# A change to a kernel

A Trainium2 kernel in Tile. Each change is traced through the code before it is run; then its result is given, and at the end why.

## The inputs

From the reference program:

~~~python
D_MODEL = 1024
BATCH = 1
SEQ = 1024
DEPTH = 1
D_FF = 2816
ROPE_THETA = 10000.0
NORM_EPS = 1e-6
Q_BLOCK = 128
H_A = 8
Q_LORA = 384
KV_LORA = 256
D_NOPE = 64
D_ROPE_A = 32
D_V_A = 64
H_IDX = 8
D_IDX = 32
TOPK_MAX = 256
DIL_PAIRS = ((128, 1), (512, 4), (2048, 16))
N_GROUPS_B = 3
H_B = 4
D_HEAD_B = 64
N_MOD = 9
COLS = (Q_LORA, KV_LORA, D_ROPE_A, D_IDX, H_IDX, 3 * N_GROUPS_B * H_B * D_HEAD_B, 2 * D_MODEL)
D_IN = sum(COLS)
WIDTH_A = H_A * D_V_A
WIDTH_B = H_B * D_HEAD_B
kernel_name = "hybrid_dsa_dilated_macaron_block"
_drawn_inputs = setup_inputs
def setup_inputs(seed: int = 0) -> dict:
    key = jax.random.key(seed)
    ks = jax.random.split(key, 32)
    L, D = DEPTH, D_MODEL
    def nrm(k, shape, fan_in):
        return jax.random.normal(k, shape, jnp.float32) * (fan_in ** -0.5)
    def gain(k, shape):
        return 1.0 + 0.05 * jax.random.normal(k, shape, jnp.float32)
    x = jax.random.normal(ks[0], (BATCH, SEQ, D), jnp.float32)
    c = jax.random.normal(ks[1], (BATCH, D), jnp.float32)
    positions = (jax.random.randint(ks[2], (BATCH, 1), 0, 512, dtype=jnp.int32)
                 + jnp.arange(SEQ, dtype=jnp.int32)[None, :])
    return {
        "x": x,
        "c": c,
        "positions": positions,
        "w_mod": 0.5 * nrm(ks[3], (L, D, N_MOD * D), D),
        "b_mod": 0.01 * jax.random.normal(ks[4], (L, N_MOD * D), jnp.float32),
        "g_pre_ffn1": gain(ks[5], (L, D)),
        "w_gate1": nrm(ks[6], (L, D, D_FF), D),
        "w_up1": nrm(ks[7], (L, D, D_FF), D),
        "w_down1": nrm(ks[8], (L, D_FF, D), D_FF),
        "g_post_ffn1": gain(ks[9], (L, D)),
        "g_pre_mix": gain(ks[10], (L, D)),
        "w_in": nrm(ks[11], (L, D, D_IN), D),
        "g_cq": gain(ks[12], (L, Q_LORA)),
        "g_ckv": gain(ks[13], (L, KV_LORA)),
        "w_uq": nrm(ks[14], (L, Q_LORA, H_A, D_NOPE + D_ROPE_A), Q_LORA),
        "w_uk": nrm(ks[15], (L, KV_LORA, H_A, D_NOPE), KV_LORA),
        "w_uv": nrm(ks[16], (L, KV_LORA, H_A, D_V_A), KV_LORA),
        "w_iq": nrm(ks[17], (L, Q_LORA, H_IDX, D_IDX), Q_LORA),
        "w_up_a": nrm(ks[18], (L, WIDTH_A, D), WIDTH_A),
        "w_up_b": nrm(ks[19], (L, WIDTH_B, D), WIDTH_B),
        "w_o": nrm(ks[20], (L, D, D), D),
        "g_post_mix": gain(ks[21], (L, D)),
        "g_pre_ffn2": gain(ks[22], (L, D)),
        "w_gate2": nrm(ks[23], (L, D, D_FF), D),
        "w_up2": nrm(ks[24], (L, D, D_FF), D),
        "w_down2": nrm(ks[25], (L, D_FF, D), D_FF),
        "g_post_ffn2": gain(ks[26], (L, D)),
    }
def setup_inputs(seed=0):
    import zlib
    import numpy as np
    out = dict(_drawn_inputs(seed))
    spreads = {}
    factors = {'b_mod': 3.125,
     'g_pre_ffn1': 4.202,
     'g_post_ffn1': 5.709,
     'g_pre_mix': 2.928,
     'g_cq': 4.743,
     'g_ckv': 4.034,
     'g_post_mix': 3.76,
     'g_pre_ffn2': 5.512,
     'g_post_ffn2': 7.714}
    for name, (base, spread) in spreads.items():
        noise = np.random.default_rng([zlib.crc32(name.encode()), seed]).standard_normal(out[name].shape)
        drawn = base * np.exp(spread * noise) if base else spread * noise
        out[name] = __import__('jax').numpy.asarray(drawn.astype(out[name].dtype))
    for name, factor in factors.items():
        out[name] = (out[name] * factor).astype(out[name].dtype)
    return out
~~~

## The kernel

This version passes the check below. Parts that the changes do not touch are left out, as marked.

~~~python
import math
from itertools import cycle
from contextlib import ExitStack
import numpy as np
import concourse.bass as bass
import concourse.tile as tile
from concourse import mybir
from concourse._compat import with_exitstack
F32 = mybir.dt.float32
F32R = mybir.dt.float32r
BF = mybir.dt.bfloat16
I32 = mybir.dt.int32
F16 = mybir.dt.float16
AF = mybir.ActivationFunctionType
ALU = mybir.AluOpType
PSUM = bass.MemoryType.PSUM
DRAM = bass.MemoryType.DRAM
D = 1024
S = 1024
DFF = 2816
P = 128
EPS = 1e-6
NB = DFF // 256
LOOK = 3
EARLY = 5
NPT, NAP = 6, 6
NEG = -1.0e30
THETA = 10000.0
def f(t):
    return t.bitcast(F32)
class Layer:
    def __init__(self, ctx, tc, aps):
# ... lines 33 to 35 left out
        ep = lambda name, bufs=1, **k: ctx.enter_context(tc.tile_pool(name=name, bufs=bufs, **k))
# ... lines 37 to 39 left out
        self.ident = self.const.tile([P, P], F32, name="ident")
# ... lines 41 to 43 left out
        self.ones = self.const.tile([P, P], F32R, name="ones")
        self.onef = self.const.tile([P, P], F32, name="onef")
        nc.gpsimd.memset(self.onef, 1.0)
        nc.vector.tensor_copy(self.ones, self.onef)
        self.identr = self.const.tile([P, P], F32R, name="identr")
        nc.vector.tensor_copy(self.identr, self.ident)
        self.mo = "tr"
        self.zero = self.const.tile([P, 1], F32, name="zero")
        nc.gpsimd.memset(self.zero, 0.0)
        self.rows = self.dram.tile([9, D], F32, name="rows")
        self.x1 = self.dram.tile([S, D], F32, name="x1")
    def raw(self, shape, name, dt=F32):
        return self.rawp.tile(shape, dt, name=name, tag="raw")
    def bank(self, name, tag="tr"):
        if tag in self.turns:
            tag = next(self.turns[tag])
        return self.ps.tile([P, 512], F32, name=name, tag=tag, bufs=2 if tag in ("pj", "tr") else 1)
    def split(self, hi, lo, src):
        self.nc.scalar.copy(hi, src)
        self.nc.vector.tensor_sub(lo, src, f(hi))
    def psplit(self, hi, lo, src):
        self.nc.scalar.copy(hi, src)
        self.nc.gpsimd.tensor_tensor(lo, src, f(hi), op=ALU.subtract)
    def rsqrt(self, out, ss, n, inv_n, role="a", E=None):
        E = E or self.nc.gpsimd
        v, y, t = (self.const.tile([P, n], F32, name=f"rs_{k}", tag=f"rs_{role}{k}", bufs=3) for k in "vyt")
        E.tensor_scalar(v, ss, -0.5 * inv_n, -0.5 * EPS, op0=ALU.mult, op1=ALU.add)
        E.tensor_scalar(y.bitcast(I32), v.bitcast(I32), -0.5, float(0x5F375A86 - 2 ** 22 - 2 ** 30),
                        op0=ALU.mult, op1=ALU.add)
        for it in range(3):
            r = y if it < 2 else out
            if n == 1:
                E.tensor_scalar(t, y, y, v, op0=ALU.mult, op1=ALU.mult)
                E.tensor_scalar(r, t, 1.5, y, op0=ALU.add, op1=ALU.mult)
            else:
                E.tensor_mul(t, y, y)
                E.tensor_mul(t, t, v)
                E.tensor_scalar(t, t, 1.5, None, op0=ALU.add)
                E.tensor_mul(r, y, t)
    def mm3(self, out, ah, al, bh, bl, start, stop):
        mm = self.nc.tensor.matmul
        mm(out, ah, bh, start=start, stop=False)
        mm(out, al, bh, start=False, stop=False)
        mm(out, ah, bl, start=False, stop=stop)
    def new_hT(self, name):
        r = []
        for h in range(2):
            r.append((self.big.tile([P, 8, 512], F32R, name=f"{name}h{h}", tag="big"),
                      self.big.tile([P, 8, 512], F32R, name=f"{name}l{h}", tag="big")))
        return r
    def emit_hT(self, hT, half, srcs, sh, tags=("tr",), ds=range(8)):
        nc = self.nc
        hi, lo = hT[half]
        for d in ds:
            b = self.bank(f"tr{d}", tag=tags[d % len(tags)])
            for j in range(4):
                nc.tensor.transpose(b[:, j * P:(j + 1) * P], srcs[j][:, d * P:(d + 1) * P], self.ident)
            nc.scalar.activation(hi[:, d, :], b, AF.Identity, bias=sh[:, d:d + 1])
            nc.vector.scalar_tensor_tensor(lo[:, d, :], b, sh[:, d:d + 1], f(hi[:, d, :]),
                                           op0=ALU.add, op1=ALU.subtract)
    def start_mod(self, tmp):
        nc, i = self.nc, self.i
        vr, self.vc = tmp[0:32, 0:P], tmp[:, P:P + 32]
        self.scol = self.const.tile([P, 8], F32, name="scol")
# ... lines 108 to 116 left out
    def mod_first(self, q, a, sh, acc, pool):
        nc, i = self.nc, self.i
        for k in range(8):
            r = pool.tile([P, 2, 256], F32, name=f"wm{k}", tag="wm")
# ... lines 121 to 131 left out
        t = self.const.tile([P, 4], F32, name="mct")
# ... lines 133 to 136 left out
        nc.vector.tensor_tensor(a[:, sl], a[:, sl], vc[:, 2, sl], op=ALU.add)
    def mod_rest(self, tile_, rows, vs):
        nc, i = self.nc, self.i
        gains = {4: "g_pre_mix", 7: "g_pre_ffn2", 2: "g_post_ffn1", 5: "g_post_mix", 8: "g_post_ffn2"}
        for v in vs:
            for h in range(2):
                c0 = v * D + h * 512
                acc = tile_("macc", F32)
                for k in range(8):
                    r = tile_("wr", F32)
                    nc.sync.dma_start(r, i["w_mod"][0, k * P:(k + 1) * P, c0:c0 + 512])
                    if k == 4:
                        bt, gt = rows[0][0:1, :], rows[1][0:1, :]
                        nc.sync.dma_start(bt, i["b_mod"][0:1, c0:c0 + 512])
                        if v in gains:
                            nc.sync.dma_start(gt, i[gains[v]][0:1, h * 512:(h + 1) * 512])
                    if k == 0:
                        nc.vector.tensor_scalar(acc, r, self.scol[:, 0:1], None, op0=ALU.mult)
                    else:
                        nc.vector.scalar_tensor_tensor(acc, r, self.scol[:, k:k + 1], acc, op0=ALU.mult, op1=ALU.add)
                    if k == 7:
                        ah, al = tile_("mah", F32R), tile_("mal", F32R)
                        self.split(ah, al, acc)
                    yield
                b = self.bank("mo", tag=self.mo)
                nc.tensor.matmul(b, self.ones, ah, start=True, stop=False)
                nc.tensor.matmul(b, self.ones, al, start=False, stop=True)
                if v in (4, 7):
                    nc.vector.scalar_tensor_tensor(bt, b[0:1, :], 1.0, bt, op0=ALU.add, op1=ALU.add)
                    nc.vector.tensor_mul(bt, bt, gt)
                else:
                    nc.vector.tensor_add(bt, b[0:1, :], bt)
                    if v in gains:
                        nc.vector.scalar_tensor_tensor(bt, bt, 1.0 if v == 5 else 0.5, gt, op0=ALU.mult, op1=ALU.mult)
                nc.sync.dma_start(self.rows[v:v + 1, h * 512:(h + 1) * 512], bt)
                yield
    def mod_cols(self, op, a, sh):
        nc, i = self.nc, self.i
        cols = self.const.tile([P, 5, 8], F32, name="cols")
        col = lambda x: x.rearrange("(k p) -> p k", p=P)
        for j, src in enumerate((i["b_mod"][0, 6 * D:7 * D], i["b_mod"][0, 7 * D:8 * D], i["g_pre_ffn2"][0])):
            nc.sync.dma_start(cols[:, j], col(src))
        for v in (7, 6):
            for h in range(2):
                c0 = v * D + h * 512
                t = op.tile([P, 2, 512], F32, name="macc", tag="p1", bufs=1)
                acc = t[:, 0]
                for kk in range(4):
                    r = op.tile([P, 2, 512], F32, name="wr", tag="p0", bufs=3)
                    nc.sync.dma_start(r, i["w_mod"][0, kk * 256:(kk + 1) * 256, c0:c0 + 512]
                                      .rearrange("(k p) f -> p k f", p=P))
                    for k in range(2):
                        o = r[:, k] if kk + k else acc
                        nc.scalar.activation(o, r[:, k], AF.Copy, scale=self.scol[:, 2 * kk + k:2 * kk + k + 1])
                        if kk + k:
                            nc.gpsimd.tensor_tensor(acc, acc, o, op=ALU.add)
                    yield
                m = op.tile([P, 2, 512], F32R, name="mah", tag="p0", bufs=3)
                self.psplit(m[:, 0], m[:, 1], acc)
                yield
                b = self.bank("mo", tag="gg")
                for l in range(2):
                    nc.tensor.matmul(b, self.ones, m[:, l], start=l == 0, stop=l == 1)
                nc.scalar.copy(t[0:1, 1], b[0:1, :])
                nc.sync.dma_start(self.rows[v:v + 1, h * 512:(h + 1) * 512], t[0:1, 1])
                yield
            nc.sync.dma_start(cols[:, 10 - v], col(self.rows[v]))
        nc.vector.tensor_tensor(sh, cols[:, 4], cols[:, 0], op=ALU.add)
        nc.vector.scalar_tensor_tensor(a, cols[:, 3], 1.0, cols[:, 1], op0=ALU.add, op1=ALU.add)
        nc.vector.tensor_tensor(a, a, cols[:, 2], op=ALU.mult)
    def turn(self, ys, d, sh, a=None):
        b = self.bank(f"tr{d}")
        for j in range(4):
            self.nc.tensor.transpose(b[:, j * P:(j + 1) * P], ys[:, j, d * P:(d + 1) * P], self.ident)
        t = ys[:, :, d * P:(d + 1) * P]
        b = b.rearrange("p (j q) -> p j q", j=4)
        if a is None:
            self.nc.vector.tensor_scalar(t, b, sh[:, d:d + 1], None, op0=ALU.add)
        elif d % 2:
            self.nc.vector.tensor_scalar(t, b, a[:, d:d + 1], sh[:, d:d + 1], op0=ALU.mult, op1=ALU.add)
        else:
            self.nc.scalar.activation(t, b, AF.Identity, bias=sh[:, d:d + 1], scale=a[:, d:d + 1])
        return t
    def vsplit(self, v, k, src, split):
        v = v[:, :, k].rearrange("p l (j q) -> p l j q", j=4)
        split(v[:, 0], v[:, 1], src)
    def first_half(self, V, y0, ds, sh, a=None):
        for d in ds:
            t = self.turn(y0, d, sh, a)
            self.vsplit(V[d // 4], d % 4, t, self.psplit if a is not None and d % 2 else self.split)
    def second_half(self, V, ys, sh, new, a=None):
        nc = self.nc
        c = lambda h, d: ys[h][:, :, d * P:(d + 1) * P]
# ... lines 230 to 248 left out
    def gate_up(self, W, raws, pools, V, wg, wu, ad):
# ... lines 250 to 252 left out
        def load(b, dh):
            for m, w in enumerate((wg, wu)):
                r = full[b, m, dh] = next(raws).tile([P, 4, 256], F32, name=f"rw{m}{dh}", tag="raw")
                nc.sync.dma_start(r, w[0, dh * 512:(dh + 1) * 512, b * 256:(b + 1) * 256]
                                  .rearrange("(k p) f -> p k f", p=P))
        def prep(b, i):
            if b in early and i < 2:
                for m, w in enumerate((wg, wu)):
                    r = self.raw([P, 4, P], f"re{m}{i}")
                    nc.sync.dma_start(r, w[0, i * 512:(i + 1) * 512, b * 256:b * 256 + P]
                                      .rearrange("(k p) f -> p k f", p=P))
                    cut(b, i, m, r)
                return
            for dh in range(2):
                if (b, 0, dh) not in full:
                    load(b, dh)
            for m in range(2):
                a11, a21, a12, a22 = (q(full[b, m, dh], j) for dh in range(2) for j in range(2))
                if i == 2:
                    if b == 0 and "s0" in pools:
                        s1 = pools["s0"][m].rearrange("p (k f) -> p k f", k=4)
                    else:
                        s1 = pools["s"].tile([P, 4, P], F32, name=f"s1{m}", tag=f"s1{m}", bufs=1)
                    tiles[b, 9, m] = s1
                    nc.gpsimd.tensor_tensor(s1, a21, a22, op=ALU.add)
                    nc.gpsimd.tensor_tensor(a21, a11, a21, op=ALU.subtract)
                    nc.gpsimd.tensor_tensor(a11, s1, a11, op=ALU.subtract)
                    nc.gpsimd.tensor_tensor(a12, a12, a11, op=ALU.subtract)
                cut(b, i, m, tiles[b, 9, m] if i == 5 else (a11, a12, a11, a21, a22, None, a12)[i])
            if i in (3, 6) and b + 1 < NB and b + 1 not in early:
                load(b + 1, i // 6)
        def cut(b, i, m, src):
            hi, lo = var[b, i, m] = [W.tile([P, 4, P], F32R, name=f"w{n}{m}", tag="w") for n in "hl"]
            (self.psplit if i == 5 or b in early and i == 0 else self.split)(hi, lo, src)
        def operands(b, i, x):
            out = lambda n, t: nc.sync.dma_start(ad[n, b], t)
            sub = lambda E, o, x, y: E.tensor_tensor(o, x, y, op=ALU.subtract)
            if i == 1:
                tiles[b, "21"] = x
                if b in early:
                    out(7, x[1])
                return
            if i != 1:
                tiles[b, {4: "22", 5: "12", 6: "11"}[i]] = x
                out({4: 1, 5: 2, 6: 0}[i], x[1])
            if i == 4:
                if b in early:
                    t = pools["p1"].tile([P, 2, 512], F32, name="p1", tag="p1", bufs=1)
                    nc.sync.dma_start(t[:, 1], ad[7, b])
                    tiles[b, "21"] = [t[:, 0], t[:, 1]]
                nc.gpsimd.tensor_tensor(x[0], tiles[b, "21"][1], x[1], op=ALU.add)
                out(3, x[0])
            if i == 6:
                (s1, _), (s3, a21), (s4, a12), (s2, a11) = (tiles[b, n] for n in ("22", "21", "12", "11"))
                sub(nc.gpsimd, s2, s1, a11)
                out(4, s2)
                sub(nc.vector, s3, a11, a21)
                out(5, s3)
                sub(nc.gpsimd, s4, a12, s2)
                out(6, s4)
        prepped = set()
        def opening(ks):
            for b in range(3):
# ... lines 316 to 323 left out
                if ks[-1] == 3:
                    t = pools["p0"].tile([P, 2, 512], F32, name="p0", tag="p0", bufs=3)
# ... lines 326 to 328 left out
        def steps(order, filler=None, ahead=()):
# ... lines 330 to 333 left out
            for s, (b, i) in enumerate(order):
# ... lines 335 to 338 left out
                for m in range(2):
# ... lines 340 to 344 left out
                    if m == 0 and i < 4:
                        if i == 0 and b in early and b > 2:
                            tiles[b, i] = [pools["x"].tile([P, 512], F32, name="px", tag="wr", bufs=4) for _ in range(2)]
                        else:
                            t = pools[f"p{i}"].tile([P, 2, 512], F32, name=f"p{i}", tag=f"p{i}", bufs=1 if i else 3)
# ... lines 350 to 364 left out
                if filler is not None and b > 2:
                    next(filler, None)
            for x in ahead:
                prep(*x)
                prepped.add(x)
        return steps
    def evac(self, junk, b, y, g, acc):
        self.nc.scalar.activation(junk, b, AF.Square, accum_out=acc)
        self.nc.vector.tensor_tensor(y, b, g, op=ALU.mult)
    def down(self, Ws, raws, wd, T, ad, y, G, junk, ss, post, nlate, filler=None):
# ... lines 375 to 379 left out
        C = lambda r, c, t: y[2 - r][:, t, dsl[c - 1]]
        sq = lambda r, c, t: ss[4 * (2 - r) + t][:, c - 1:c]
        add = lambda o, x, b, op=ALU.add: nc.vector.tensor_tensor(o, x, b, op=op)
        def normed(r, c, t, E):
            nc.scalar.activation(junk(), C(r, c, t), AF.Square, accum_out=sq(r, c, t))
            E.tensor_tensor(C(r, c, t), C(r, c, t), G[:, dsl[c - 1]], op=ALU.mult)
        def o1(b, t):
            nc.scalar.copy(C(1, 1, t), b)
        def o7(b, t):
            add(C(2, 1, t), C(1, 1, t), b)
        def o6(b, t):
            add(C(1, 2, t), C(1, 1, t), b)
            add(C(2, 1, t), C(2, 1, t), b)
        def o5(b, t):
            add(C(1, 2, t), C(1, 2, t), b)
            add(C(2, 2, t), C(2, 1, t), b)
            normed(2, 2, t, nc.vector)
        def o4(b, t):
            add(C(2, 1, t), C(2, 1, t), b, ALU.subtract)
            normed(2, 1, t, nc.vector)
        def o2(b, t):
            add(C(1, 1, t), C(1, 1, t), b)
            normed(1, 1, t, nc.vector)
        def o3(b, t):
            add(C(1, 2, t), C(1, 2, t), b)
            normed(1, 2, t, nc.vector)
# ... lines 406 to 408 left out
        bg = iter(())
        for n, (A, B, end) in enumerate(prods):
# ... lines 411 to 414 left out
            def mul(t, j, w, a):
                ts = slice(t * P, (t + 1) * P)
                self.mm3(bk[t], a[0][:, ts], a[1][:, ts], w[0], w[1], j == 0, j == NB - 1)
            def load(src, name, j, m):
                r = raws(n, j).tile([P, 2, 512], F32, name=name, tag="raw")
                nc.sync.dma_start(r[:, 0:m], src[:, j:j + m])
                return r
            for j in range(NB):
# ... lines 423 to 431 left out
                w, a = ([Ws(n, j).tile([P, 512], F32R, name=f"{m}{x}", tag="w") for x in "hl"] for m in "da")
# ... lines 433 to 452 left out
        for _ in post(1):
            pass
    def mixer_consts(self, pool):
        nc = self.nc
        tri = pool.tile([P, 256], BF, name="tri")
# ... lines 458 to 460 left out
        band = pool.tile([P, 384], BF, name="band")
# ... lines 462 to 467 left out
        res = pool.tile([P, 384], BF, name="res")
# ... lines 469 to 474 left out
    def rope_tables(self):
        nc = self.nc
        sh = [P, 16, 32]
# ... lines 478 to 489 left out
        nc.vector.tensor_tensor(r, pf.unsqueeze(2).to_broadcast(sh), inv.unsqueeze(1).to_broadcast(sh), op=ALU.mult)
# ... lines 491 to 507 left out
        self.csd = self.dram.tile([2, P, 8, 3, 32], F32, name="csd")
        for o in range(2):
            nc.scalar.activation(cs[o][:, :, 0, :], k[:, 8 * o:8 * o + 8], AF.Sin)
            nc.sync.dma_start(self.csd[o], cs[o])
    def rope(self, out1, out2, x1, x2, c, s, t, shape):
        nc = self.nc
        cb, sb = c.to_broadcast(shape), s.to_broadcast(shape)
        nc.vector.tensor_tensor(out1, x1, cb, op=ALU.mult)
        nc.vector.tensor_tensor(t[0], x2, sb, op=ALU.mult)
        nc.vector.tensor_tensor(out2, x2, cb, op=ALU.mult)
        nc.vector.tensor_tensor(t[1], x1, sb, op=ALU.mult)
        nc.vector.tensor_tensor(out1, out1, t[0], op=ALU.subtract)
        nc.vector.tensor_tensor(out2, out2, t[1], op=ALU.add)
    def load_w(self, W, src, n, name, rows=1024, per=None, split=None, rawp=None, hi=None):
# ... lines 522 to 525 left out
        for k0 in range(0, nk, per):
            m = min(per, nk - k0)
            r = (rawp or self.rawp).tile([P, m, n], F32, name=f"{name}r", tag="raw")
            nc.sync.dma_start(r, src[k0 * P:(k0 + m) * P, :].rearrange("(k p) f -> p k f", p=P))
            for j in range(m):
                hi = W.tile([P, n], F32R, name=f"{name}h", tag="w") if room is None else room[:, k0 + j]
                lo = W.tile([P, n], F32R, name=f"{name}l", tag="w")
# ... lines 533 to 536 left out
    def mixer_front(self, uT, second, W, cp, ce, mk, tb):
# ... lines 538 to 540 left out
        kiT = cp.tile([P, S], F32R, name="kiT")
        qn = [tb.tile([P, 8, P], F32, name=f"qn{j}") for j in range(2)]
        wi = cp.tile([P, 8, 8], F32, name="wi")
        rl2 = [tb.tile([P, 512], F32, name=f"rl{j}") for j in range(2)]
        cqh = [cp.tile([P, 3, 512], F32R, name=f"cqh{h}") for h in range(2)]
        cql = [cp.tile([P, 3, 512], F32R, name=f"cql{h}") for h in range(2)]
        self.ckvd = self.dram.tile([8, P, 4, P], F32, name="ckvd")
        gq = ce.tile([P, 384], F32, name="gq")
        nc.sync.dma_start(gq, i["g_cq"][0:1, :].broadcast_to([P, 384]))
        gk = ce.tile([P, 256], F32, name="gk")
        nc.sync.dma_start(gk, i["g_ckv"][0:1, :].broadcast_to([P, 256]))
        self.cs = tb.tile([P, 8, 2, 32], F32, name="cs")
        nc.sync.dma_start(self.cs, self.csd[0, :, :, 0:2, :])
        misc = ce.tile([P, 8, 72], F32, name="misc")
        ss = ce.tile([P, 16], F32, name="css")
        rs = ce.tile([P, 16], F32, name="crs")
        for part, (c0, n, nn, g) in enumerate(((0, 384, 384, gq), (384, 328, 256, gk))):
# ... lines 558 to 561 left out
            for t in range(8):
# ... lines 563 to 573 left out
                junk = ce.tile([P, 384], BF, name="cjunk", bufs=1)
# ... lines 575 to 619 left out
        self.krd = self.dram.tile([2, P, S], F32, name="krd")
# ... lines 621 to 631 left out
        for t in range(2, 8):
# ... lines 633 to 657 left out
            sct = idxp.tile([P, n], F32, name=f"isc{t}")
# ... lines 659 to 680 left out
        self.qd = self.dram.tile([2, 8, P, 8, P], F32, name="qd")
# ... lines 682 to 713 left out
    def topk(self, sc, pool, mask, off, bp):
        nc = self.nc
        A = [7, 4]
        order = [t for t in range(2, 8) if t not in A] + A
        nd = 6 - len(A)
        col = {t: j for j, t in enumerate(order)}
        dv, ac = slice(0, nd), slice(nd, 6)
        pb = pool.tile([P, 6], I32, name="pb")
        cand = pool.tile([P, 6], I32, name="cand")
        acc = pool.tile([P, 6], I32, name="acc")
        cnt = pool.tile([P, 6], F32, name="cnt")
        need = pool.tile([P, 6], F32, name="need")
        thr = pool.tile([P, 6], F32, name="thr")
        one = lambda x, t: x[:, col[t]:col[t] + 1]
        room = lambda t: mask[:, off[t]:off[t] + (t + 1) * P]
        def count(op, v, tiles):
            for t in tiles:
                nc.vector.tensor_scalar(mask[:, :(t + 1) * P], sc[t], 0.0 if v is None else one(f(v), t), 0.0,
                                        op0=op, op1=ALU.add, accum_out=one(cnt, t))
# ... lines 733 to 760 left out
        for t in range(2, 8):
            n = (t + 1) * P
            T = one(f(pb), t)
            e = room(t)
            s = self.rawp.tile([P, S], F16, name="scan", bufs=1)[:, :n]
# ... lines 766 to 770 left out
    def gates(self, uT, gp):
        nc, i = self.nc, self.i
        self.gd = self.dram.tile([16, P, S], F32, name="gd")
        gw = [gp.tile([P, 2, P], F32R, name=f"gw{j}") for j in range(8)]
        gr = [gp.tile([P, 2, P], F32, name=f"gr{j}") for j in range(4)]
        gt = [gp.tile([P, 512], F32, name=f"gt{j}") for j in range(2)]
# ... lines 777 to 790 left out
    def branch_b(self, uT, W, bp, last, gates, raws):
        nc, i = self.nc, self.i
        w_in = i["w_in"][0]
        self.bd = self.dram.tile([S, 3, 264], F32, name="bd")
        scale = 64 ** -0.5
        b2 = lambda name, dt=F32, bufs=3: bp.tile([P, 512], dt, name=name, tag=name, bufs=bufs)
        KH, KL = (bp.tile([P, 4, 3, P], F32R, name=n) for n in ("bKH", "bKL"))
        self.vd = self.dram.tile([2, 8, P, 512], F32, name="vd")
        st4 = lambda x, d, T: x[:, d, T // 2::4]
        for g in (0, None, 1, 2):
# ... lines 801 to 803 left out
            for k in range(8):
                src = w_in[k * P:(k + 1) * P, 712:3016].rearrange("p (j g e) -> p j g e", j=3, g=3)
                hi = W.tile([P, 512], F32R, name="wqh", tag="w")
                lo = W.tile([P, 512], F32R, name="wql", tag="w")
# ... lines 808 to 814 left out
                if g == 0:
                    v = W.tile([P, 2, 256], F32R, name="wv", tag="w")
# ... lines 817 to 825 left out
            if g is None:
                for T in range(8):
# ... lines 828 to 831 left out
                    V = self.rawp.tile([P, 2, 4, 2, 64], F32R, name="bW", bufs=2)
# ... lines 833 to 837 left out
            for T in range(8):
# ... lines 839 to 852 left out
                cs = bp.tile([P, 3, 32], F32, name="bcs", bufs=2)
# ... lines 854 to 861 left out
                V = bp.tile([P, 4, 2, 64], F32R, name="bV", bufs=3)
# ... lines 863 to 866 left out
                t12 = bp.tile([P, 512], F32, name="brt", bufs=1)
# ... lines 868 to 877 left out
                qn = bp.tile([P, 4, 2, 64], F32R, name="bqn", bufs=1)
                qs = qk[:, 0:256].rearrange("p (h e) -> p h e", h=4)
                self.psplit(qn[:, :, 0, :], qn[:, :, 1, :], qs)
                kh = bp.tile([P, 4, 2, 64], F32R, name="bkh", bufs=1)
                kl = bp.tile([P, 4, 2, 64], F32R, name="bkl", bufs=1)
                ks = qk[:, 256:512].rearrange("p (h e) -> p h e", h=4).unsqueeze(2).to_broadcast([P, 4, 2, 64])
                self.psplit(kh, kl, ks)
                qT = bp.tile([P, 4, P], F32R, name="bqT", bufs=1)
# ... lines 886 to 898 left out
                Pm = [bp.tile([P, 2, 256], F32, name="bP", tag="bP", bufs=2) for _ in range(2)]
                ob = bp.tile([P, 264], F32, name="ob", bufs=3)
# ... lines 901 to 918 left out
                for kb, _ in blocks:
# ... lines 920 to 923 left out
                    pts[kb] = [bp.tile([P, 512], F32R, name="bPT", tag="bPT", bufs=4) for _ in range(2)]
# ... lines 925 to 944 left out
    def combine_b(self, ap, oB, t):
        nc = self.nc
        r = ap.tile([P, 3, 264], F32, name="br", bufs=2)
        nc.sync.dma_start(r, self.bd[t * P:(t + 1) * P])
        m, l = r[:, :, 260:264], r[:, :, 256:260]
        M = ap.tile([P, 4], F32, name="cM", bufs=2)
        nc.vector.tensor_tensor(M, m[:, 0], m[:, 1], op=ALU.min)
        nc.vector.tensor_tensor(M, M, m[:, 2], op=ALU.min)
        e = ap.tile([P, 3, 4], F32, name="ce", bufs=2)
# ... lines 954 to 969 left out
    def branch_a(self, aw, ap, late, G, mask, off):
# ... lines 971 to 974 left out
        def weights(src, c0, n, tag):
            r = self.raw([P, 2, n], "akw")
            nc.sync.dma_start(r, src.rearrange("r h e -> r (h e)")[:, c0:c0 + n].rearrange("(k p) f -> p k f", p=P))
            w = aw.tile([P, 2, 2, n], F32R, name=tag, tag=tag, bufs=1)
            self.split(w[:, 0], w[:, 1], r)
            return w
        KK = self.big.tile([P, 2, 2, S], F32R, name="KK", tag="big")
        QQ = self.big.tile([P, 2, 2, 8, P], F32R, name="aq", tag="big")
        w0 = weights(i["w_uk"][0], 0, P, "wk")
        KE = [[KK[:, 0], KK[:, 1]], [ap.tile([P, 2, S], F32R, name=f"K{e}1") for e in "eo"]]
# ... lines 985 to 989 left out
        VV = {}
        oA = {}
        def keys(p):
            w = w0 if p == 0 else weights(i["w_uk"][0], p * P, P, "wk")
            K = KE[p % 2]
            for h in range(2):
                sl = slice(h * 512, (h + 1) * 512)
                b = self.bank("kpj", tag="gg")
                for k in range(2):
                    self.mm3(b, w[:, 0, k, :], w[:, 1, k, :], ckv[:, 4 * h:4 * h + 4, k, :],
                             ckv[:, 4 * h:4 * h + 4, 2 + k, :], k == 0, k == 1)
                for e in range(2):
                    rr = slice(64 * e, 64 * e + 64)
                    self.split(K[e][rr, 0, sl], K[e][rr, 1, sl], b[rr, :])
        def values(p2):
            w = weights(i["w_uv"][0], p2 * 256, 256, "wv")
            for x in range(2):
                VV[2 * p2 + x] = late.tile([P, 8, 2, P], F32R, name="aV", bufs=3)
# ... lines 1008 to 1020 left out
        def queries(p):
            for e in range(2):
                for l in range(2):
                    nc.sync.dma_start(f(QQ[:, e, l]), self.qd[l, 2 * p + e])
# ... lines 1025 to 1028 left out
        def begin(p):
            if p < 3:
                keys(p + 1)
            if p == 1:
                values(1)
            if p == 2:
                state["oB"] = G.rearrange("p (l k q) -> p l k q", l=2, k=2)
        def scores(p, e, g, t):
            K, Q, n = KE[p % 2][e], QQ[:, e], (t + 1) * P
            Pm = ap.tile([P, S], F32, name="aP", bufs=NAP)[:, :n]
            mx = late.tile([P, 2], F32, name="mx", bufs=4)
            if t == 2 * g:
                state["st"] = late.tile([P, 2], F32, name="st", bufs=4)
# ... lines 1042 to 1054 left out
        def mix(p, e, g, t):
            nj = 2 * g + 2
            if t == 2 * g:
                state["pt"] = [[late.tile([P, 4, 256], F32R, name="pt", tag="pt", bufs=NPT) for _ in range(2)]
                               for _ in range((nj + 3) // 4)]
                if e == 0 and g == 3:
                    state["of"] = [late.tile([P, 512], F32, name="of", bufs=2) for _ in range(2)]
                    if p % 2 == 0:
                        oA[p // 2] = self.big.tile([P, 2, 2, S], F32R, name="oA", tag="big")
# ... lines 1064 to 1085 left out
            tmp = late.tile([P, 256], F32, name="otmp", bufs=2)
# ... lines 1087 to 1104 left out
        oB = state["oB"]
        pre = self.big.tile([P, 4, 2, 512], F32R, name="wup", tag="big")
# ... lines 1107 to 1111 left out
    def mixer_out(self, W, zp, gab, oA, oB, wa0, filler):
        nc, i = self.nc, self.i
        z = [[zp.tile([P, 8, 512], F32R, name=f"z{h}{l}", tag="z", bufs=3) if h + l else
              self.big.tile([P, 8, 512], F32R, name="z00", tag="big") for l in range(2)] for h in range(2)]
        for cg in range(2):
            ah, al = self.load_w(W, i["w_up_a"][0][:, 512:1024], 512, "wua", rows=512) if cg else wa0
            bh, bl = self.load_w(W, i["w_up_b"][0][:, cg * 512:(cg + 1) * 512], 512, "wub", rows=256)
            for mm in range(4):
                m = 4 * cg + mm
                cl = slice(mm * P, (mm + 1) * P)
                ga, gb = gab[:, 2 * (m % 2), :], gab[:, 2 * (m % 2) + 1, :]
                nc.sync.dma_start(ga, self.gd[m])
                nc.sync.dma_start(gb, self.gd[8 + m])
                for h in range(2):
                    sl = slice(h * 512, (h + 1) * 512)
                    ba = self.bank("upa", tag="pj")
                    for k in range(4):
                        self.mm3(ba, ah[k][:, cl], al[k][:, cl], oA[k // 2][:, 0, k % 2, sl],
                                 oA[k // 2][:, 1, k % 2, sl], k == 0, k == 3)
                    bb = self.bank("upb", tag="pj")
                    for k in range(2):
                        self.mm3(bb, bh[k][:, cl], bl[k][:, cl], oB[:, 0, k, sl], oB[:, 1, k, sl], k == 0, k == 1)
                    nc.vector.scalar_tensor_tensor(ga[:, sl], ga[:, sl], 1.0, ba, op0=ALU.add, op1=ALU.mult)
                    nc.vector.scalar_tensor_tensor(gb[:, sl], gb[:, sl], 1.0, bb, op0=ALU.add, op1=ALU.mult)
                    nc.vector.tensor_add(ga[:, sl], ga[:, sl], gb[:, sl])
                    nc.scalar.activation(z[h][0][:, m, :], ga[:, sl], AF.Copy, scale=0.5)
                    nc.vector.scalar_tensor_tensor(z[h][1][:, m, :], ga[:, sl], 0.5, f(z[h][0][:, m, :]),
                                                   op0=ALU.mult, op1=ALU.subtract)
                    next(filler, None)
        return z
    def row(self, tile_, v):
        self.nc.sync.dma_start(tile_, self.rows[v:v + 1, :].broadcast_to([P, D]))
    def residual(self, y, xt, s1, r1, E):
        nc = self.nc
        E.tensor_tensor(s1[:, 0:1], s1[:, 0:1], s1[:, 1:2], op=ALU.add)
        self.rsqrt(r1, s1[:, 0:1], 1, 1.0 / D, "r", E)
        nc.vector.scalar_tensor_tensor(xt, y, r1, xt, op0=ALU.mult, op1=ALU.add)
    def prenorm(self, yt, xt, A, s1, r1, E):
        nc = self.nc
        nc.scalar.activation(yt, xt, AF.Square, accum_out=s1)
        self.rsqrt(r1, s1, 1, 1.0 / D, "p", E)
        if A is None:
            nc.vector.tensor_scalar(yt, xt, r1, None, op0=ALU.mult)
        else:
            nc.vector.scalar_tensor_tensor(yt, xt, r1, A, op0=ALU.mult, op1=ALU.mult)
@with_exitstack
def layer_kernel(ctx, tc, aps, out):
    nc = tc.nc
    L = Layer(ctx, tc, aps)
    x = aps["x"][0]
    tok = lambda t: slice(t * P, (t + 1) * P)
    pool = lambda name, bufs=1, **k: tc.tile_pool(name=name, bufs=bufs, reuse_waits="tile", **k)
    L.ps = ctx.enter_context(pool("ps", space=PSUM))
    gu_turns = lambda: {"pj": cycle(("pj", "s", "o", "pj", "pt", "gg"))}
    sums = lambda: [L.const.tile([P, 4], F32, name="sums", bufs=8) for t in range(8)]
    operands = lambda n: L.dram.tile([8, NB, P, 512], F32, name=f"act{n}")
    L.turns = gu_turns()
    right, ix = ExitStack(), ExitStack()
    y1 = right.enter_context(pool("fy", side="right")).tile([P, 4, D], F32, name="y1")
    bigv = lambda i: L.big.tile([P, 2, 4, 512], F32R, name=f"V{i}", tag="big")
    ad = operands(1)
    with pool("w1", 12) as W, pool("g1") as wk, pool("r1", 5) as L.rawp:
        jkf = [wk.tile([P, 512], F32, name=f"junk{j}") for j in range(2)]
        y = [L.big.tile([P, 4, D], F32, name="y0", tag="big"), y1]
        vc = wk.tile([P, 168], F32, name="vcs")
        L.start_mod(vc)
        sh = L.const.tile([P, 8], F32, name="sh1")
        a = vc[:, 160:168]
        V = [bigv(0), bigv(1)] + [None] * 5
        def norm(h, scale):
            s2 = L.const.tile([P, 4], F32, name=f"ss{h}")
            for t in range(4):
                nc.sync.dma_start(y[h][:, t, :], x[tok(4 * h + t), :])
                nc.scalar.activation(jks[t % 2], y[h][:, t, :], AF.Square, accum_out=s2[:, t:t + 1])
            rs = L.const.tile([P, 4], F32, name=f"rs{h}")
            L.rsqrt(rs, s2, 4, 1.0 / D)
            for t in range(4):
                scale(y[h][:, t, :], rs[:, t:t + 1])
        jks = [wk.tile([P, D], BF, name="jks", tag="macc")] * 2
# ... lines 1191 to 1194 left out
        GU = L.gate_up(W, cycle((L.rawp,)), pools, V, aps["w_gate1"], aps["w_up1"], ad)
# ... lines 1196 to 1208 left out
        with pool("vp") as vp:
            L.second_half(V, y, sh, lambda i: vp.tile([P, 2, 4, 512], F32R, name=f"V{i}") if i in (3, 5, 6)
# ... lines 1211 to 1215 left out
            mod = lambda vs: L.mod_rest(lambda name, dt: wk.tile([P, 512], dt, name=name, **(
                {} if name == "macc" else dict(tag="wr", bufs=4))), jkf, vs)
            fill = mod((2, 3, 4))
            GU([(b, i) for b in range(EARLY) for i in range(2, 7)] + [(b, i) for b in range(EARLY, NB) for i in range(7)], fill)
            L.turns = {}
        p1.close()
        with pool("dr", 4) as dr, pool("dw", 14) as dw, pool("f1") as fp:
            for _ in fill:
                pass
            right.close()
            y1 = right.enter_context(pool("fy2", side="right")).tile([P, 4, D], F32, name="y1")
            y = [L.big.tile([P, 4, D], F32, name="y0", tag="big"), y1]
            TT = [L.big.tile([P, 8, 512], F32, name="TT", tag="big") for _ in range(2)]
            A1 = fp.tile([P, D], F32, name="A1")
            A2 = fp.tile([P, D], F32, name="A2")
            L.row(A1, 2)
            L.row(A2, 4)
            sh2 = L.const.tile([P, 8], F32, name="sh2")
            nc.sync.dma_start(sh2, L.rows[3].rearrange("(k p) -> p k", p=P))
            ss = sums()
            uT = []
            jkb = fp.tile([P, 512], BF, name="jkb")
            def post1(h):
                for t in range(4 * h, 4 * h + 4):
                    yt = y[h][:, t % 4, :]
                    xt = fp.tile([P, D], F32, name="xt", bufs=3)
                    nc.sync.dma_start(xt, x[tok(t), :])
                    E = nc.vector if t in (4, 6) else nc.gpsimd
                    L.residual(yt, xt, ss[t], ss[t][:, 2:3], E)
                    yield
                    nc.sync.dma_start(L.x1[tok(t), :], xt)
                    L.prenorm(yt, xt, A2, ss[t][:, 2:3], ss[t][:, 3:4], E)
                    yield
                uT.append([L.big.tile([P, 8, 512], F32R, name=f"u{x}{h}", tag="big") for x in "hl"])
                if h == 0:
                    for _ in range(3):
                        yield
                    for d in range(8):
                        L.emit_hT(uT, 0, [y[0][:, j, :] for j in range(4)], sh2, ds=(d,))
                        yield
            Ws = lambda n, j: W if n == 0 or n < 6 and j % 2 == 0 else dw
            raws = lambda n, j: L.rawp if n == 0 or n < 6 and j // 2 % 2 == 0 else dr
            L.down(Ws, raws, aps["w_down1"], lambda j: TT[j // 8][:, j % 8], ad, y, A1, lambda: jkb, ss, post1, 2, mod((8, 5)))
    off, o = {}, 0
# ... lines 1260 to 1262 left out
    with pool("mk") as mk:
        mask = mk.tile([P, o], BF, name="mask")
        L.turns = {}
        with pool("wa", 16) as W, pool("r2", 4) as L.rawp, pool("cp") as cp, pool("ce") as ce, pool("tb") as tb:
            def second():
                L.emit_hT(uT, 1, [y1[:, j, :] for j in range(4)], sh2)
                right.close()
                ixp = ix.enter_context(pool("ix", side="right"))
                return right.enter_context(pool("gp", side="right")), ixp
            sc, gp, ixp = L.mixer_front(uT, second, W, cp, ce, mk, tb)
        with pool("wb", 24) as W, pool("bp") as bp, pool("r3", 2) as L.rawp:
            def raws():
                right.close()
                return right.enter_context(pool("r7", 3, side="right"))
# ... lines 1277 to 1281 left out
        G = gq.tile([P, 4096], F32R, name="gbuf")
        with pool("r4", 2, side="right") as L.rawp, pool("aw", side="right") as aw, pool("ap") as ap, pool("al") as late:
            oA, oB, wa0 = L.branch_a(aw, ap, late, G, mask, off)
    x2 = L.dram.tile([S, D], F32, name="x2")
    ad = operands(2)
    L.turns = {"pj": cycle(("pj", "s", "pj", "pt"))}
    with pool("w3", 13) as W, pool("r5", 3) as L.rawp, pool("o2") as op:
        sh = L.const.tile([P, 8], F32, name="sh3")
        a3 = L.const.tile([P, 8], F32, name="a3")
        fill = L.mod_cols(op, a3, sh)
        jk = op.tile([P, 512], BF, name="junk")
        with pool("zp") as zp:
            z = L.mixer_out(W, zp, zp.tile([P, 4, D], F32, name="gab", tag="gab"), oA, oB, wa0, fill)
            G = op.tile([P, D], F32, name="G2", tag="p2")
            L.row(G, 5)
            right.close()
            ys = [None, None]
            V = [None] * 7
            ss = sums()
            for h in range(2):
                ys[h] = L.big.tile([P, 4, D], F32, name=f"wy{h}", tag="big")
                xt = zp.tile([P, 4, D], F32, name=f"xt{h}", tag="gab")
                nc.sync.dma_start(xt, L.x1[4 * h * P:(4 * h + 4) * P, :].rearrange("(t p) d -> p t d", p=P))
                for c in range(2):
                    cl = slice(c * 512, (c + 1) * 512)
                    room = zp.tile([P, 8, 512], F32R, name="wohi", tag="z", bufs=3) if h and c else None
                    wh, wl = L.load_w(W, aps["w_o"][0][:, cl], 512, "wo", hi=room)
                    for j in range(4):
                        b = L.bank("wo", tag="pj")
                        for k in range(8):
                            L.mm3(b, z[h][0][:, k, tok(j)], z[h][1][:, k, tok(j)], wh[k], wl[k], k == 0, k == 7)
                        L.evac(jk, b, ys[h][:, j, cl], G[:, cl], ss[4 * h + j][:, c:c + 1])
                        next(fill, None)
                for j in range(4):
                    t = 4 * h + j
                    L.residual(ys[h][:, j, :], xt[:, j, :], ss[t], ss[t][:, 2:3], nc.vector)
                    nc.sync.dma_start(x2[tok(t), :], xt[:, j, :])
                    L.prenorm(ys[h][:, j, :], xt[:, j, :], None, ss[t][:, 2:3], ss[t][:, 3:4], nc.vector)
                if h == 0:
                    for _ in fill:
                        pass
                    V[0], V[1] = bigv(0), bigv(1)
                    L.first_half(V, ys[0], range(8), sh, a3)
        L.turns = gu_turns()
        r6x = ExitStack()
        r6 = r6x.enter_context(pool("r6", 2))
        with pool("vp2") as vp:
            r5 = L.rawp
            GU = L.gate_up(W, cycle((r5, r5, r5, r6, r6)), {"p0": op, "p1": op, "p2": op, "p3": vp, "s": vp}, V,
                           aps["w_gate2"], aps["w_up2"], ad)
            L.second_half(V, ys, sh, lambda i: bigv(i) if i == 4 else
                          vp.tile([P, 2, 4, 512], F32R, name=f"V{i}"), a3)
# ... lines 1334 to 1336 left out
        with r6x, pool("dr2", 6) as dr, pool("dw2", 24) as dw:
            y = [L.big.tile([P, 4, D], F32, name=f"y{h}", tag="big") for h in range(2)]
            TT = [L.big.tile([P, 8, 512], F32, name="TT", tag="big") for _ in range(2)]
            G3 = op.tile([P, D], F32, name="G3", tag="p1")
            L.row(G3, 8)
            ss = sums()
            def post2(h):
                for t in range(4 * h, 4 * h + 4):
                    xt = op.tile([P, D], F32, name="xt", tag="p0", bufs=3)
                    nc.sync.dma_start(xt, x2[tok(t), :])
                    if h == 0:
                        L.residual(y[0][:, t, :], xt, ss[t], ss[t][:, 2:3], nc.gpsimd)
                        nc.sync.dma_start(out[0, tok(t), :], xt)
                        yield
                        continue
                    s1, yt = ss[t], y[1][:, t % 4, :]
                    nc.vector.tensor_tensor(s1[:, 0:1], s1[:, 0:1], s1[:, 1:2], op=ALU.add)
                    L.rsqrt(s1[:, 2:3], s1[:, 0:1], 1, 1.0 / D, "r" if t < 7 else "p", nc.gpsimd if t < 7 else nc.vector)
                    for c in range(2):
                        sl = slice(512 * c, 512 * c + 512)
                        nc.vector.scalar_tensor_tensor(xt[:, sl], yt[:, sl], s1[:, 2:3], xt[:, sl],
                                                       op0=ALU.mult, op1=ALU.add)
                        (nc.sync if c else nc.scalar).dma_start(out[0, tok(t), sl], xt[:, sl])
                    yield
# ... lines 1361 to 1364 left out
_INS = ["x", "c", "positions", "w_mod", "b_mod", "g_pre_ffn1", "w_gate1", "w_up1", "w_down1", "g_post_ffn1",
        "g_pre_mix", "w_in", "g_cq", "g_ckv", "w_uq", "w_uk", "w_uv", "w_iq", "w_up_a", "w_up_b", "w_o",
        "g_post_mix", "g_pre_ffn2", "w_gate2", "w_up2", "w_down2", "g_post_ffn2"]
def kernel(**inputs):
# ... lines 1369 to 1372 left out
    arrays, aps = {}, {}
    for name in _INS:
        a = np.ascontiguousarray(inputs[name])
        arrays[f"in_{name}_dram"] = a
        aps[name] = nc.dram_tensor(f"in_{name}_dram", a.shape, mybir.dt.from_np(a.dtype), kind="ExternalInput").ap()
    out = nc.dram_tensor("out_0_dram", (1, S, D), F32, kind="ExternalOutput").ap()
# ... lines 1379 to 1383 left out
~~~

## The check

Each version is built for the chip and then run in the instruction-level simulator with its race detector on. The run must end, and the outputs must be finite and agree with the reference within bounds. A version can fail by a data race, a semaphore race, a deadlock, NaN or inf, wrong values, a read of memory that it has not written, or a refusal by the build. The simulator fills memory that was never written with NaN and refuses most reads of bytes that still belong to an earlier tile. Tile gives a tile its slot at its first write; tiles of one tag take their slots in the order in which the code first writes them, while other ready work may be reordered; a deadlock over slots is found when the kernel is built.

## Change 1, to the kernel above

~~~diff
--- before.py
+++ after.py
@@ -75,6 +75,10 @@
             if n == 1:
                 E.tensor_scalar(t, y, y, v, op0=ALU.mult, op1=ALU.mult)
                 E.tensor_scalar(r, t, 1.5, y, op0=ALU.add, op1=ALU.mult)
+            elif E is self.nc.vector:
+                E.tensor_mul(t, y, y)
+                E.tensor_mul(t, t, v)
+                E.scalar_tensor_tensor(r, t, 1.5, y, op0=ALU.add, op1=ALU.mult)
             else:
                 E.tensor_mul(t, y, y)
                 E.tensor_mul(t, t, v)
@@ -176,7 +180,7 @@
         col = lambda x: x.rearrange("(k p) -> p k", p=P)
         for j, src in enumerate((i["b_mod"][0, 6 * D:7 * D], i["b_mod"][0, 7 * D:8 * D], i["g_pre_ffn2"][0])):
             nc.sync.dma_start(cols[:, j], col(src))
-        for v in (7, 6):
+        for v in (7, 6, 8):
             for h in range(2):
                 c0 = v * D + h * 512
                 t = op.tile([P, 2, 512], F32, name="macc", tag="p1", bufs=1)
@@ -200,10 +204,12 @@
                 nc.scalar.copy(t[0:1, 1], b[0:1, :])
                 nc.sync.dma_start(self.rows[v:v + 1, h * 512:(h + 1) * 512], t[0:1, 1])
                 yield
-            nc.sync.dma_start(cols[:, 10 - v], col(self.rows[v]))
-        nc.vector.tensor_tensor(sh, cols[:, 4], cols[:, 0], op=ALU.add)
-        nc.vector.scalar_tensor_tensor(a, cols[:, 3], 1.0, cols[:, 1], op0=ALU.add, op1=ALU.add)
-        nc.vector.tensor_tensor(a, a, cols[:, 2], op=ALU.mult)
+            if v < 8:
+                nc.sync.dma_start(cols[:, 10 - v], col(self.rows[v]))
+            if v == 6:
+                nc.vector.tensor_tensor(sh, cols[:, 4], cols[:, 0], op=ALU.add)
+                nc.vector.scalar_tensor_tensor(a, cols[:, 3], 1.0, cols[:, 1], op0=ALU.add, op1=ALU.add)
+                nc.vector.tensor_tensor(a, a, cols[:, 2], op=ALU.mult)
     def turn(self, ys, d, sh, a=None):
         b = self.bank(f"tr{d}")
         for j in range(4):
@@ -362,7 +368,7 @@
                         else:
                             nc.gpsimd.tensor_tensor(x[1], x[1], x[0], op=ALU.mult)
                             operands(b, i, x)
-                if filler is not None and b > 2:
+                if filler is not None and b > 0:
                     next(filler, None)
             for x in ahead:
                 prep(*x)
@@ -1215,7 +1221,7 @@
             pools.update(p2=fs, p3=fs, s=fs)
             mod = lambda vs: L.mod_rest(lambda name, dt: wk.tile([P, 512], dt, name=name, **(
                 {} if name == "macc" else dict(tag="wr", bufs=4))), jkf, vs)
-            fill = mod((2, 3, 4))
+            fill = mod((2, 3, 4, 5))
             GU([(b, i) for b in range(EARLY) for i in range(2, 7)] + [(b, i) for b in range(EARLY, NB) for i in range(7)], fill)
             L.turns = {}
         p1.close()
@@ -1232,30 +1238,38 @@
             L.row(A2, 4)
             sh2 = L.const.tile([P, 8], F32, name="sh2")
             nc.sync.dma_start(sh2, L.rows[3].rearrange("(k p) -> p k", p=P))
-            ss = sums()
+            sq = [fp.tile([P, 4, 4], F32, name=f"sq{h}") for h in range(2)]
+            ss = [sq[t // 4][:, t % 4, :] for t in range(8)]
             uT = []
             jkb = fp.tile([P, 512], BF, name="jkb")
             def post1(h):
-                for t in range(4 * h, 4 * h + 4):
-                    yt = y[h][:, t % 4, :]
+                s0, s1, r0, r1 = (sq[h][:, :, q] for q in range(4))
+                nc.vector.tensor_tensor(s0, s0, s1, op=ALU.add)
+                L.rsqrt(r0, s0, 4, 1.0 / D, "a", nc.vector)
+                yield
+                for j in range(4):
+                    yt, t = y[h][:, j, :], tok(4 * h + j)
                     xt = fp.tile([P, D], F32, name="xt", bufs=3)
-                    nc.sync.dma_start(xt, x[tok(t), :])
-                    E = nc.vector if t in (4, 6) else nc.gpsimd
-                    L.residual(yt, xt, ss[t], ss[t][:, 2:3], E)
+                    nc.sync.dma_start(xt, x[t, :])
+                    nc.vector.scalar_tensor_tensor(yt, yt, sq[h][:, j, 2:3], xt, op0=ALU.mult, op1=ALU.add)
+                    nc.sync.dma_start(L.x1[t, :], yt)
+                    nc.scalar.activation(xt, yt, AF.Square, accum_out=sq[h][:, j, 1:2])
                     yield
-                    nc.sync.dma_start(L.x1[tok(t), :], xt)
-                    L.prenorm(yt, xt, A2, ss[t][:, 2:3], ss[t][:, 3:4], E)
+                L.rsqrt(r1, s1, 4, 1.0 / D, "a", nc.vector)
+                for j in range(4):
+                    yt = y[h][:, j, :]
+                    nc.vector.scalar_tensor_tensor(yt, yt, sq[h][:, j, 3:4], A2, op0=ALU.mult, op1=ALU.mult)
                     yield
                 uT.append([L.big.tile([P, 8, 512], F32R, name=f"u{x}{h}", tag="big") for x in "hl"])
                 if h == 0:
-                    for _ in range(3):
+                    for _ in range(2):
                         yield
                     for d in range(8):
                         L.emit_hT(uT, 0, [y[0][:, j, :] for j in range(4)], sh2, ds=(d,))
                         yield
             Ws = lambda n, j: W if n == 0 or n < 6 and j % 2 == 0 else dw
             raws = lambda n, j: L.rawp if n == 0 or n < 6 and j // 2 % 2 == 0 else dr
-            L.down(Ws, raws, aps["w_down1"], lambda j: TT[j // 8][:, j % 8], ad, y, A1, lambda: jkb, ss, post1, 2, mod((8, 5)))
+            L.down(Ws, raws, aps["w_down1"], lambda j: TT[j // 8][:, j % 8], ad, y, A1, lambda: jkb, ss, post1, 2)
     off, o = {}, 0
     for t in range(2, 8):
         off[t] = o
@@ -1291,9 +1305,9 @@
         fill = L.mod_cols(op, a3, sh)
         jk = op.tile([P, 512], BF, name="junk")
         with pool("zp") as zp:
-            z = L.mixer_out(W, zp, zp.tile([P, 4, D], F32, name="gab", tag="gab"), oA, oB, wa0, fill)
             G = op.tile([P, D], F32, name="G2", tag="p2")
             L.row(G, 5)
+            z = L.mixer_out(W, zp, zp.tile([P, 4, D], F32, name="gab", tag="gab"), oA, oB, wa0, fill)
             right.close()
             ys = [None, None]
             V = [None] * 7
@@ -1317,9 +1331,11 @@
                     L.residual(ys[h][:, j, :], xt[:, j, :], ss[t], ss[t][:, 2:3], nc.vector)
                     nc.sync.dma_start(x2[tok(t), :], xt[:, j, :])
                     L.prenorm(ys[h][:, j, :], xt[:, j, :], None, ss[t][:, 2:3], ss[t][:, 3:4], nc.vector)
-                if h == 0:
+                if h:
                     for _ in fill:
                         pass
+                else:
+                    next(fill)
                     V[0], V[1] = bigv(0), bigv(1)
                     L.first_half(V, ys[0], range(8), sh, a3)
         L.turns = gu_turns()
@@ -1339,6 +1355,11 @@
             TT = [L.big.tile([P, 8, 512], F32, name="TT", tag="big") for _ in range(2)]
             G3 = op.tile([P, D], F32, name="G3", tag="p1")
             L.row(G3, 8)
+            bg = [op.tile([P, D], F32, name="bg", tag="p0", bufs=3) for _ in range(2)]
+            nc.sync.dma_start(bg[0], aps["b_mod"][0:1, 8 * D:9 * D].broadcast_to([P, D]))
+            nc.sync.dma_start(bg[1], aps["g_post_ffn2"][0:1, :].broadcast_to([P, D]))
+            nc.vector.tensor_tensor(G3, G3, bg[0], op=ALU.add)
+            nc.vector.scalar_tensor_tensor(G3, G3, 0.5, bg[1], op0=ALU.mult, op1=ALU.mult)
             ss = sums()
             def post2(h):
                 for t in range(4 * h, 4 * h + 4):
~~~

### Trace

1. Hunks, in order.
- `rsqrt`: for n > 1 on Vector, the last add and multiply become one `scalar_tensor_tensor`.
- `mod_cols`: v runs over (7, 6, 8); `sh` and `a` are formed when v == 6. Touches op tags p0/p1, bank gg, `rows[8]`.
- `steps`: the filler advances from b > 0. Touches wk tags wr/macc, `jkf`, bank `self.mo`.
- First-FFN fill becomes (2, 3, 4, 5), and `down` loses mod((8, 5)).
- `post1`: two [P,4,4] tiles `sq`, batched rsqrt, residual written in place in y.
- Row 5 is loaded into G2 (op tag p2) before `mixer_out`.
- Fill is drained after h = 1; one `next(fill)` precedes `first_half`.
- G3: raw row 8 plus bias and gain through two tiles `bg` (op tag p0).

2. `rsqrt`, Vector branch. t = y·y, t = t·v, then r = (t + 1.5)·y, the old formula. Trips 0 and 1 write y in place; trip 2 writes `out`, a [P,4] view of step 4. All operands are SBUF F32 starting at partition 0. v, y and t are [P,4] const tiles of role "a". If `E is self.nc.vector` were false, the old branch would compute the same value.

3. Does `mod_cols` have `sh` and `a3` ready for `first_half`? Each (v, h) yields 4 + 1 + 1 = 6 times, so v = 7 and 6 give 24 and all three give 36. `mixer_out` calls next 2·4·2 = 16 times and the h = 0 projection 2·4 = 8 times: 24 in total, which stops at the last yield of v = 6, h = 1. The new `next(fill)` is number 25: it issues `cols[:, 4]`, computes `sh` and `a`, then loads v = 8, kk = 0 and yields. The count is exact, and the values are written ahead of `first_half` in code order.

4. Remaining trips: 11. The h = 1 projection takes 8 and `for _ in fill` takes 3, ending with the DMA of `rows[8]` second half. `cols[:, 10 - v]` would be column 2 at v = 8, but `if v < 8` skips it. The suspended generator holds the p1 accumulator during `first_half`; that code uses only tr banks, ys and V. The p1 tile is let go before GU asks for it. Bank gg is not in the turns then in force (pj, s, pj, pt). Closed.

5. Is row 8 still right? It used to be 0.5·(m + b)·g. Now `rows[8]` holds m from `nc.scalar.copy(t[0:1, 1], b[0:1, :])`; G3 = m, then + `bg[0]`, then 0.5·G3·`bg[1]`. Same value. `L.row(G3, 8)` follows both row writes in code order on a tracked DRAM tile. `bg` takes two of three 4096-byte p0 slots; later `xt` tiles take the third and then those freed by the two Vector operations. Those operations do not depend on any `xt`, so there is no cycle.

6. Filler count in the first FFN. Four rows give 4·2·9 = 72 yields. The order has 5·5 + 6·7 = 67 entries; minus five at b = 0 gives 62 calls. `for _ in fill` takes the remaining 10 before `L.row(A2, 4)`, the load of `rows[3]` and, much later, row 5. Row 5 keeps factor 1.0 and g_post_mix. wk is still open at the drain.

7. Does the earlier start meet a live slot? `px` tiles for b = 3 and 4 take tag wr, bufs 4, from `pools["x"]`, whose pool is assigned in unprinted lines. Should it be wk, the four `px` tiles fill the tag. By `operands`, those of b = 3 stay live up to i = 6. The first `wr` DMA, coded after (1, 2), then waits for readers coded after it.
   A cycle would need work of b = 1..3 to depend on mod work. Mod writes macc, wr, `jkf`, bank "tr" and `rows`; GU of b ≥ 1 uses pj, s, o, pt, gg and its own pools. The `px` tiles were first written during i = 0, ahead of every new wr tile. Other ready work can pass the held DMA. In the old version the first call came after (3, 2), with those `px` tiles equally live, so this kind of wait is longer, not new. No cycle follows from the printed lines.

8. `jkf` and b = 0. If `pools["s0"]` is `jkf`, s1 of b = 0 lives there until variant 5 is cut. The first mod write of `bt` is at k = 4, the fifth call, after (1, 6). The last b = 0 step is coded before that, and Tile orders the overwrite after the read. For b ≥ 1, s1 comes from `pools["s"]`.

9. `post1` sums. `sq(r, c, t)` in `down` writes `ss[4*(2-r)+t][:, c-1:c]`, now `sq[h][:, t, 0:1]` and `[..1:2]`. All eight sums of a half are written before `s0 + s1`, provided post(0) starts after all four tiles of o5 and o4. For post(1) the printed loop after all products shows it. The start of post(0) is in omitted lines of `down`; previously t = 0 alone was read first, so this is the one timing premise left unseen.

10. `post1` values. y = y·r0 + x goes into yt; the DMA stores yt into x1; Square writes `xt` as junk and its sum into column 1, whose old content was already consumed by s0. Does `accum_out` overwrite? The old `prenorm` accumulated into `ss[t][:, 2:3]`, which held the residual's rsqrt, and gave right results, which fits an overwrite, so it likely does. Then r1 reads column 1 of four tiles, and yt is scaled by column 3 and A2. That overwrite waits for the x1 DMA and for Square as tracked accesses. Same-engine read-after-write of a [P,1] scalar needs a wait, as the Trainium skill's VectorE page warns; Tile supplies semaphores here, since no line is inside a critical section.

11. Yield count of post1(0): old 8 + 3 + 8 = 19; new 1 + 4 + 4 + 2 + 8 = 19. `emit_hT` starts after 11 yields in both, so the first writes of the `u` tiles in tag big keep their place against the other products.

12. `down` without filler. The parameter default is `filler=None`; how the omitted lines advance it is not seen. Space grows by the two 64-byte-per-partition `sq` tiles before padding; the total cannot be formed.

13. G2 moved. Row 5 was stored in the first FFN, and tag p2 has no other user until GU. `mod_cols` uses only p0 and p1. The `evac` reads of G follow the load.

14. Weighing. No fault is met. The riskiest new access is the early `wr` first write in step 7, closed by the absence of any GU read of mod output and by the old start `b > 2`, which already met live `px` tiles. Second is the batched read of `sq` in post(0). The forecast is that the version passes, with the omitted lines of `down` and `steps` as the residual risk.

Verdict before the run: it passes the check (chance of passing: 77 in 100).

### Result

The version passed the check. It also gave the right result on a Trainium2 chip.

## Why change 1 passed

A near version read memory that it had not written, or went out of bounds:

~~~text
RuntimeError: Attempt to read data for sbuf tensor a3_15811 (id: 2077) accessed memory that's uninitialized
~~~

From that version to this one:

~~~diff
--- before.py
+++ after.py
@@ -1336,4 +1336,5 @@
                         pass
                 else:
+                    next(fill)
                     V[0], V[1] = bigv(0), bigv(1)
                     L.first_half(V, ys[0], range(8), sh, a3)
~~~

The closest place to break is the hand-over of `a3` and `sh` from the suspended generator `fill` to `L.first_half(V, ys[0], range(8), sh, a3)`. For v = 7 and 6 `mod_cols` yields 2·2·6 = 24 times. `mixer_out` advances it 2·4·2 = 16 times and the h = 0 projection 2·4 = 8 times, again 24. The generator then stands at the last yield of v = 6, ahead of `if v == 6:` and the three Vector lines that write `sh` and `a`. The added `next(fill)` is resume 25. It runs them, goes on to v = 8 and yields, so the writes come before `turn` reads `a[:, d:d + 1]`.

The near version differs only by lacking that line. There resume 25 is the first `next(fill, None)` of the h = 1 projection, in code after `first_half`. The read of `a3` has no earlier write, and its run stopped with `sbuf tensor a3_15811` "uninitialized". The first reader is likely the d = 0 activation in `turn`; the message names only the tensor.

The kernel before the change was protected by `for _ in fill: pass` under `if h == 0:`. The rule comes from the code (a Python generator emits nothing past its yield) and from the message.

The trace in hindsight. The forecast was right. Step 3 decided it: 6 yields per (v, h), 24 calls, number 25 writing `sh` and `a`. Recounted, the 11 yields left in step 4, the 72, 67, 62 and 10 of step 6, and the 19 and 11 of step 11 all hold.

Step 7 claims more than the printed lines show in "By `operands`, those of b = 3 stay live up to i = 6": the `px` tiles are `tiles[b, 0]`, and `operands` has no case for i = 0; whether they come back as its `x` at a later i rests on left-out lines of `steps`, so the statement may be true but is not shown. Step 14 ranks the `wr` write first, though the one-call margin of step 3 was thinner.

Steps 7, 8, 9 and 12 leaned on left-out lines; the pass settles their doubts about a slot cycle, early reads of `sq`, the missing filler and space for this version.

To carry over. When a generator that emits instructions is no longer drained before a consumer, count its yields against every `next` and check that the code after the last counted yield, where the consumer's tiles are written, is resumed before the first read.
